# A change to a kernel

A Trainium2 kernel in raw Bass. Each change is traced through the code before it is run; then its result is given, and at the end why.

## The inputs

From the reference program:

~~~python
D_MODEL = 1024
BATCH = 1
SEQ = 512
DEPTH = 1
MEM_LEN = 256
A_HEADS = 8
A_HEAD_DIM = 64
A_WIDTH = A_HEADS * A_HEAD_DIM
MOBA_BLOCK = 256
MOBA_TOPK = 3
Q_BLOCK = 128
G_HEADS = 4
G_WIDTH = D_MODEL - A_WIDTH
G_HEAD_V = G_WIDTH // G_HEADS
G_KEY_WIDTH = G_WIDTH // 2
G_HEAD_K = G_KEY_WIDTH // G_HEADS
G_GATE_RANK = 16
G_GATE_NORM = 16.0
G_CHUNK = 64
MIX_WIDTH = A_WIDTH + G_WIDTH
IN_SPLITS = (A_WIDTH, A_WIDTH, A_WIDTH, G_KEY_WIDTH, G_KEY_WIDTH, G_WIDTH, G_GATE_RANK, G_WIDTH)
IN_COLS = 3 * A_WIDTH + 2 * G_KEY_WIDTH + G_WIDTH + G_GATE_RANK + G_WIDTH
X_HEADS = 4
X_HEAD_DIM = D_MODEL // X_HEADS
D_FF = 4 * D_MODEL
RP_BUCKETS = 32
RP_MAX_DIST = 128
EPS = 1e-6
GMLP_WIDTH = 512
GMLP_GROUPS = 4
GMLP_GROUP_DIM = GMLP_WIDTH // GMLP_GROUPS
CHUNK = 128
ATTN_PATTERNS = ((128, 1), (512, 4), (2048, 16))
N_ATTN_GROUPS = len(ATTN_PATTERNS)
HEADS_PER_GROUP = 4
HEAD_DIM = 128
ATTN_GROUP_WIDTH = HEADS_PER_GROUP * HEAD_DIM
ROPE_DIM = HEAD_DIM // 4
def setup_inputs(seed=0):
    out = dict(first_inputs(seed))
    for name, value in second_inputs(seed + 1).items():
        if name != "x":
            out[name + "_2"] = value
    return out
def setup_inputs(seed=0):
    import zlib
    import numpy as np
    out = dict(_drawn_inputs(seed))
    spreads = {}
    factors = {'norm_xattn': 8.0,
     'norm_mem': 6.001,
     'b_gate_2': 8.0,
     'ln_v_bias_2': 5.854,
     'norm_mlp': 3.855}
    for name, (base, spread) in spreads.items():
        noise = np.random.default_rng([zlib.crc32(name.encode()), seed]).standard_normal(out[name].shape)
        drawn = base * np.exp(spread * noise) if base else spread * noise
        out[name] = __import__('jax').numpy.asarray(drawn.astype(out[name].dtype))
    for name, factor in factors.items():
        out[name] = (out[name] * factor).astype(out[name].dtype)
    return out
~~~

## The kernel

This version passes the check below. Parts that the changes do not touch are left out, as marked.

~~~python
import math
from contextlib import ExitStack
from itertools import chain
import numpy as np
import concourse.bass as bass
from concourse import mybir
F32 = mybir.dt.float32
F32R = mybir.dt.float32r
I32 = mybir.dt.int32
ACT = mybir.ActivationFunctionType
ALU = mybir.AluOpType
AX = mybir.AxisListType
P = 128
T = 512
TT = T // P
D = 1024
KC = D // P
M = 256
MT = M // P
A_HEADS, A_DIM = 8, 64
# ... lines 21 to 25 left out
B_HEADS, B_DIM = 4, 128
PATTERNS = 3
RADIUS = 64
ROPE_DIM = 32
# ... lines 30 to 33 left out
LEVELS = (64, 32, 16, 8, 4, 2, 1)
# ... lines 35 to 76 left out
    def __init__(self, n, slot, source, load):
        self.n, self.slot, self.source, self.load = n, slot, source, load
class Step:
# ... lines 80 to 86 stand in the diff
        self.rows, self.half, self.bank, self.blk, self.mid = rows, half, bank, blk, mid
        self.first, self.splits = first, splits
        self.ready, self.qk_ready, self.after = ready, qk_ready, after
        self.tiles, self.gains, self.chunks, self.row, self.row_n = tiles, gains, chunks, row, row_n
        self.of = of
        self.fused = fused
        self.units, self.tiles_free, self.held = units, tiles_free, held
        self.roped, self.packed, self.rstd, self.xn, self.hi, self.xrows, self.smax, self.merged = (
            roped, packed, rstd, xn, hi, xrows, smax, merged)
        self.part, self.sum_a, self.sq = part, sum_a, sq
# ... lines 97 to 102 stand in the diff
    def __init__(self):
        self.items, self.body, self.open = [], None, []
        self.fills, self.counts = [0] * 8, {}
# ... lines 106 to 109 left out
        self.mine, self.coming = [], [self.unit(("first", t)) for t in range(4)]
# ... lines 111 to 121 left out
    def count(self, name, n):
        c = [self.counts.get(name, 0), 0]
        self.counts[name] = c[0] + n
        if self.body is not None:
            self.open.append((c, ("count", name)))
        return c
    def add(self, kind, banks=(), counts=(), **more):
        fields = dict(more)
        for name, n in dict(counts).items():
            fields[name] = self.count(name, n)
        st = Step(kind, list(banks), [self.fill(b) for b in banks], **fields)
        (self.items if self.body is None else self.body).append(st)
        return st
# ... lines 135 to 147 left out
    def units_of(self, g):
        out, first = [], self.n_units
# ... lines 150 to 177 left out
        elif kind in UNITS:
# ... lines 179 to 182 left out
        self.before = (list(self.fills), dict(self.counts), self.group, self.n_units, self.n_raw, self.n_down)
# ... lines 184 to 215 left out
    def bank_steps(self, out, major, src, rows=KC, banks=4, halves=1, ready=None, blk=0, mid=None, dst=None, p=None,
             after=None, fused=False, pairs=False, by_tile=False, halved=None, of=None, in_parts=False, banks_at=None):
# ... lines 218 to 224 left out
        steps = halves * banks
# ... lines 226 to 287 left out
    def products(self, dst, first=False):
# ... lines 289 to 299 left out
        held = self.count("lo_a", 7)
        for j in range(7):
# ... lines 302 to 309 left out
            yield self.add("product", banks, n=j, dst=dst, first=first, splits=splits,
                           units=[self.placed(self.mine[j])], held=held, of=ends, sum_a=sums, sq=squared)
        self.last_bank = 5
def at(count, turn, plus=0):
    value, growth = count
    if turn is None or growth == 0:
        return value + plus
    assert value + plus > 0
    return turn * growth + (value + plus)
SIDE = (4, 5, 6, 7)
CAUSAL = [(i, k) for i in range(TT) for k in range(i + 1)]
BAND = [(n // 2, (n + 1) // 2) for n in range(2 * TT - 1)]
OWN = [(i, i) for i in range(TT)]
SCORES = (3, 4, 5, 6, 7)
# ... lines 324 to 327 left out
def make_schedule():
    s = Schedule()
    s.applied, s.scaled_at, s.rstd_at, s.gained = [None] * TT, [None] * TT, {}, {}
# ... lines 331 to 338 left out
    def scale_by(src, tt):
        st = s.add("scale", counts={"rstd": 1, "xn": 1}, src=src, n=tt)
        if tt == 0:
            s.scaled = st.xn
    def scale(src, tt, at_):
        scale_rms(src, tt, at_)
        scale_by(src, tt)
# ... lines 346 to 352 stand in the diff
    def square(mode, tt, half, st, row_n):
# ... lines 354 to 362 stand in the diff
        st = s.add("moments", (), {"rstd": 1}, mode=mode, n=tt, yg=yg, mean=s.added["mix" if mode == "mix" else (mode, tt)])
        s.rstd_at[mode, tt] = st.rstd[0]
    def apply(mode, tt):
        counts = {"final": {"xn": 1}, "mix": {"xrows": 2}, "last": {}}[mode]
        from_psum = mode == "mix"
        st = s.add("apply", (), counts, mode=mode, n=tt, rstd=[s.rstd_at[mode, tt], 0],
                   made=None if from_psum else [s.gained[mode, tt], 0], ready=s.gained[mode, tt] if from_psum else None)
        s.applied[tt] = st.xrows
        s.scaled_at[tt] = st.xn
    def again(tt):
        made = [s.counts.get("sq_sum", 0), 0]
        guard(("again", tt), ("sq_sum", made), (tt, tt + 1), EPS)
        st = s.add("again", (), {"rstd": 1, "sq_sum": 2}, n=tt, xrows=s.applied[tt], mean=s.added["again", tt])
        s.rstd_at["again", tt] = st.rstd[0]
    def gain(tt):
        st = s.add("gain", (), {"xn": 2}, n=tt, rstd=[s.rstd_at["again", tt], 0])
# ... lines 379 to 381 left out
        st = s.add("turn2", (b, b + 1), mode=mode, n=tt, xn=s.scaled_at[tt])
        s.turned[tt] = st
        return filled_by(st)
    def turned(tt, sides=(0, 1), lowered_too=True):
# ... lines 386 to 389 left out
    def lowered(tt, sides=(0, 1)):
# ... lines 391 to 393 left out
        for tt in range(TT):
# ... lines 395 to 398 left out
    def all_out():
        return [(b, s.fills_of(b), 0) for b in range(8)]
# ... lines 401 to 403 left out
        def up(after=None):
            s.gemm("up", "T", "act", pairs=True, dst=dst, after=after)
        def down(first=False):
# ... lines 407 to 411 left out
        down(first=True)
# ... lines 413 to 420 left out
        up(after="fold")
        after_last()
        steps = s.bank_steps("add", "tok", "parts", rows=4, halves=2, dst=dst)
# ... lines 424 to 427 left out
        last(s.bank_steps("add", "tok", "act", rows=4, halves=2, dst=dst, by_tile=True))
    for tt in range(TT):
# ... lines 430 to 437 left out
    steps = s.bank_steps("vg", "tok", "act")
# ... lines 439 to 441 left out
    last = len(LEVELS)
    s.levels = {last: s.add("level", SIDE, n=last, qk_ready=qk_ready)}
    go(steps, 4)
    steps = chain(s.bank_steps("rg", "tok", "act"), s.bank_steps("qa", "T", "act"), s.bank_steps("ka", "T", "act"),
                  s.bank_steps("va", "tok", "act", banks_at=(0, 1, 2, 0)))
# ... lines 447 to 458 left out
    for tt in range(MT):
        scale("mem", tt, "mem")
    go(steps, 1)
    scored, turned_p, values = [], [], []
    def scores(p):
        scored.append(s.add("sa_qk", SCORES, {"smax": 7}, n=p))
# ... lines 465 to 471 stand in the diff
        s.add("sa_out", counts={"hi": 1}, n=p, of=values[p])
    def mem_turn(chunks, banks):
        st = s.add("mem_turn", banks, {"hi": len(chunks)}, chunks=chunks, xn=s.scaled)
        return [(st.banks[n // 2], st.fill[n // 2], 1) for n in range(len(chunks))]
# ... lines 476 to 485 left out
    steps = chain(s.bank_steps("kx", "T", "memT", ready=mem_ready, blk=0, banks_at=(0, 1, 0, 1)),
                  s.bank_steps("kx", "T", "memT", blk=1, banks_at=(0, 1, 0, 1)),
                  s.bank_steps("vx", "tok", "memT", banks=2, blk=0), s.bank_steps("vx", "tok", "memT", banks=2, blk=1))
    for p in range(1, A_HEADS // 2):
# ... lines 490 to 502 left out
        else:
            go(steps, 1)
            first = s.items.pop()
# ... lines 506 to 517 left out
    st = s.add("og_turn", (4, 5, 6, 7), {"hi": 4})
# ... lines 519 to 525 left out
    steps = s.bank_steps("qx", "T", "act", ready=act_ready, blk=0)
# ... lines 527 to 530 left out
    steps = s.bank_steps("qx", "T", "act", blk=1)
# ... lines 532 to 541 left out
    xo = s.ahead(s.bank_steps("add", "tok", "mid", dst="x", blk=0, in_parts=True))
# ... lines 543 to 557 left out
    tile_by_tile(s.bank_steps("add", "tok", "mid", dst="x", blk=1), lambda tt: scale("x", tt, "evac"))
# ... lines 559 to 561 left out
    roped = [None]
    def project(p, halved=None, of=None):
        for dst in ("q", "k"):
            yield from s.bank_steps("rope", "T", "act", halved=halved if dst == "q" else None, of=of, dst=dst, p=p, after=roped[0])
            roped[0] = s.add("rope", counts={"roped": 1, "packed": 0}, dst=dst, p=p).roped
    def first_end(steps):
        turned_at = [None] * TT
        for tt in range(TT):
            square("final", tt, 0, next(steps), 1)
# ... lines 571 to 576 stand in the diff
            s.add("split", splits_lo=coming[tt + 1:tt + 2])
            if tt >= 1:
                turned_at[tt - 1] = turn2("final", tt - 1)
            moments("final", tt)
            if tt >= 1:
                turned(tt - 1, lowered_too=False)
            if tt < 2:
                s.add("split", splits=coming[tt + 2:tt + 3], splits_lo=[])
        next(steps, None)
        of = []
        s.add("half", of=of, ready=turned_at[0] + turned_at[1], banks_of=(0, 3))
        lowered(2)
        apply("final", 3)
        turned_at[3] = turn2("final", 3)
        turned(3)
        s.add("half", of=of, ready=[], banks_of=(3, 4))
        s.add("row2", counts={"rstd": 1, "xrows": TT}, made=[s.gained["final", 0], 0])
        s.project0 = project(0, turned_at[2] + turned_at[3], of)
        go(s.project0, 4)
    s.gemm("up", "T", "act", ready=act_ready, pairs=True)
    run_mlp("x", lambda: s.add("load2", ready=all_out()), first_end)
    go(s.project0, 16)
    for p in range(PATTERNS):
        s.gemm("v2", "tok", "act", p=p)
        v_ready, mine = ready(), roped[0]
        qk_banks = lambda h: (4, 5) if p == 0 else (4 + h % 2,)
        t_banks = (4, 5) if p == 0 else (6,)
        steps = project(p + 1) if p + 1 < PATTERNS else s.bank_steps("v", "tok", "act")
        qk = s.add("bt_qk", qk_banks(0), {"smax": 1}, h=0, p=p, roped=mine)
        for h in range(B_HEADS):
            go(steps, 1)
            t = s.add("bt_t", t_banks, h=h, p=p, ready=filled_by(qk))
            early = p > 0 and h + 1 < B_HEADS
# ... lines 610 to 628 left out
    steps = s.bank_steps("gate", "T", "act", blk=0)
    go(steps, 4)
    s.add("ybsum", ready=attended)
    steps = s.bank_steps("gate", "T", "act", blk=1)
# ... lines 633 to 645 left out
    first = list(s.bank_steps("mix", "tok", "act", ready=merged_ready, blk=0))
    guard("mix", ("sq_mix", first[-1].yg), (4, 8), EPS)
    steps, turned_at = s.bank_steps("mix", "tok", "act", blk=1), []
    for tt in range(TT):
        st = next(steps)
# ... lines 651 to 661 left out
        if tt >= 1:
            turned(tt - 1, (1,))
        else:
            s.add("split", splits=[s.split_of(s.coming[3], s.early_free)])
    next(steps, None)
    of = []
    s.add("half", of=of, ready=turned_at[0] + turned_at[1], banks_of=(0, 2))
    turned_at.append(turn2("mix", 3))
    turned(3)
    s.add("half", of=of, ready=[], banks_of=(2, 4))
    s.add("park", ready=all_out()[4:])
    s.gemm("up", "T", "act", pairs=True, halved=turned_at[2] + turned_at[3], of=of)
    def second_end(steps):
        for tt in range(TT):
# ... lines 676 to 681 stand in the diff
        apply("last", 3)
    run_mlp("y", lambda: None, second_end)
    return s
def two_blocks(nc, a, out):
    s = make_schedule()
    with ExitStack() as ctx:
        def sem(name):
            return ctx.enter_context(nc.semaphore(name))
        slab_bytes = 212800 + 8 * 1024
        base = -(-nc.sbuf_base // 64) * 64
        ctx.enter_context(nc.sbuf_tensor("slab", [P, slab_bytes], mybir.dt.uint8, align_bytes=64))
        top = [0]
        KB = 1024
# ... lines 695 to 707 left out
        act_hi = place("act_hi", "act", [KC, T], F32R)
        act_lo = place("act_lo", "act", [KC, T], F32R, 16 * KB)
# ... lines 710 to 721 left out
        row = const("row", [D])
# ... lines 723 to 725 left out
        rstd = const("rstd", [16])
# ... lines 727 to 734 left out
        nmax = const("nmax", [A_HEADS, TT])
        den = const("den", [A_HEADS, TT])
        rden = const("rden", [A_HEADS, TT])
# ... lines 738 to 792 left out
        sq = place("sq", "v", [4, T])
# ... lines 794 to 826 left out
        gained = {"final": y, "mix": h_tok, "last": h_tok}
        psum = ctx.enter_context(nc.psum_tensor("banks", [P, 8, 512], F32))
        bias_dram = nc.dram_tensor("bias_dram", [A_HEADS, REL], F32).ap()
        skew_dram = nc.dram_tensor("skew_dram", [A_HEADS, P, REL], F32).ap()
        stat_dram = nc.dram_tensor("stat_dram", [PATTERNS, T, B_HEADS * 2], F32).ap()
# ... lines 832 to 835 left out
        raw_in = [sem(f"raw_in{n}") for n in range(RAW)]
        first_in = [sem(f"first_in{n}") for n in range(4)]
# ... lines 838 to 843 stand in the diff
        fold_made, parked, x_again = sem("fold_made"), sem("parked"), sem("x_again")
        sq_made = sem("sq_made")
        hi_a, lo_a, sum_a = sem("hi_a"), sem("lo_a"), sem("sum_a")
# ... lines 847 to 859 left out
        smax, shares_made, row_scored = sem("smax"), sem("shares_made"), sem("row_scored")
# ... lines 861 to 864 left out
        packed, roped = sem("packed"), sem("roped")
        row_in = sem("row_in")
# ... lines 867 to 872 left out
        merged = sem("merged")
        stored = sem("stored")
        yb_first = sem("yb_first")
        xg_first, xg_last = sem("xg_first"), sem("xg_last")
        row2_in, row3_in = sem("row2_in"), sem("row3_in")
        out_made = sem("out_made")
        sq_mix, sq_sum, mean_made = sem("sq_mix"), sem("sq_sum"), sem("mean_made")
# ... lines 880 to 897 left out
        def wait_ready(eng, ready, turn):
            for b, count, plus in ready:
                wait(eng, bank_free[b], at(count, turn, plus))
# ... lines 901 to 909 left out
        def col(name, n=0, rows=P):
            return cols[0:rows, COLS[name] + n:COLS[name] + n + 1]
# ... lines 912 to 953 left out
        block = ctx.enter_context(nc.Block())
# ... lines 955 to 1000 left out
        def _(pe):
# ... lines 1002 to 1064 left out
            def part_of(steps, h, ready, turn):
                pe.wait_ge(lo_w, at(steps[0].units[h][0], turn, 1))
                wait_ready(pe, ready, turn)
                for st in steps:
                    if h == 0:
                        begin(st.bank, st.fill[0], turn)
                    for k in (2 * h, 2 * h + 1):
                        mm = contract(st, k, h)
                    if h == 3:
                        mm.then_inc(bank_done[st.bank], 1)
            def half_of(steps, side, ready, turn):
                tokens = slice(2 * P * side, 2 * P * side + 2 * P)
                wait_ready(pe, ready, turn)
                for st in steps:
                    if side == 0:
                        begin(st.bank, st.fill[0], turn)
                    for k in range(st.rows):
                        if side == 0 and st.nth == 0 and k % 2 == 0:
                            pe.wait_ge(lo_w, at(st.units[k // 2][0], turn, 1))
                        mm = contract(st, k, k // 2, tokens)
                        if side == 1 and st.nth == TT - 1 and k in (1, 3, 5):
                            mm.then_inc(tile_done, 1)
                    if side == 1:
                        mm.then_inc(bank_done[st.bank], 1)
            def handle(st, turn):
                k = st.kind
                if k == "gemm":
                    gemm(st, turn)
                elif k == "part":
                    part_of(st.of, st.n, st.ready, turn)
                elif k == "half":
                    first, end = st.banks_of
                    half_of(st.of[first:end], 0, st.ready, turn)
                elif k == "turn2":
                    src = h_tok if st.mode == "final" else y
                    for g, b in enumerate(st.banks):
                        if g == 0 or st.mode == "mix":
                            pe.wait_ge(xn_made, at(st.xn, turn, g + 1))
                        begin(b, st.fill[g], turn)
                        for c in range(4):
                            mm = pe.transpose(psum[:, b, c * P:c * P + P], src[:, st.n, (4 * g + c) * P:(4 * g + c + 1) * P], ident[:])
                        mm.then_inc(bank_done[b], 1)
                elif k == "product":
                    unit, slot = st.units[0]
                    pe.wait_ge(lo_w, at(unit, turn, 1))
                    pe.wait_ge(lo_a, at(st.held, turn, st.n - 6))
                    for t, b in enumerate(st.banks):
                        begin(b, st.fill[t], turn)
                        for c in range(2):
                            mm = product(psum[:, b, :], [x_[:, st.n, c, t * P:t * P + P] for x_ in (a_hi, a_lo)],
# ... lines 1115 to 1121 stand in the diff
                                warm(24)
                                pe.wait_ge(ident_in, 16)
# ... lines 1124 to 1135 stand in the diff
                    begin(4, st.fill[0], turn)
                    pe.wait_ge(glr_lo, 1)
                    for c in range(KC):
                        mm = product(psum[:, 4, :], (g_hi[:, c, :], g_lo[:, c, :]), (act_hi[:, c, :], act_lo[:, c, :]),
                                     c == 0, c == KC - 1)
# ... lines 1141 to 1214 left out
                elif k == "mem_turn":
                    pe.wait_ge(xn_made, at(st.xn, turn, MT))
# ... lines 1217 to 1230 left out
                elif k == "sa_qk":
                    for n, (head, i, bank, c0) in enumerate(SCORE_PLACES):
# ... lines 1233 to 1239 left out
                        if (head, i) == (0, 1):
                            mm.then_inc(row_scored, 1)
                        if all(places[2] != bank for places in SCORE_PLACES[n + 1:]):
                            mm.then_inc(bank_done[b], 1)
                elif k == "sa_t":
# ... lines 1245 to 1252 stand in the diff
                        if n % 4 == 3:
                            mm.then_inc(bank_done[b], 1)
                elif k == "sa_pv":
# ... lines 1256 to 1266 left out
                elif k == "bt_t":
                    blocks, src = blocks_of(st.p), p_b(st)
# ... lines 1269 to 1360 left out
        def _(act):
# ... lines 1362 to 1441 left out
            def handle(st, turn):
# ... lines 1443 to 1488 left out
                elif k == "square":
# ... lines 1490 to 1498 left out
                    act.activation(waste[:, 0, part], y[:, tt, part], ACT.Square, scale=D ** -0.5, accum_out=halves[st.half]
                                   ).then_inc(sq_sum, 1)
                    act.wait_ge(sq_sum, at(st.sq_sum, turn, 1))
                elif k == "moments":
                    tt = st.n
                    one = lambda t_, n: t_[:, n + tt:n + tt + 1]
                    if st.mode == "mix":
                        act.wait_ge(sq_mix, at(st.yg, turn, 1))
                    act.wait_ge(mean_made, at(st.mean, turn, 1))
                    first = one(sumsq, 4)
                    if st.mode == "final":
                        first = one(sumsq, 12)
                        then(act.activation(first, one(sumsq, 0), ACT.Identity, scale=EPS, bias=one(sumsq, 4)))
                    then(act.activation(one(lnv, 0), one(sumsq, 8), ACT.Ln, bias=first))
                    act.activation(one(rstd, 0), one(lnv, 0), ACT.Exp, scale=-0.5).then_inc(rstd_made, 1)
                elif k == "row2":
                    then(act.activation(lnv[:, 4:8], sumsq[:, 0:4], ACT.Ln, bias=eps[:, 0:1]))
                    act.activation(rstd[:, 4:8], lnv[:, 4:8], ACT.Exp, scale=-0.5).then_inc(rstd_made, 1)
                elif k == "again":
                    tt = st.n
                    halves = [sumsq[:, tt:tt + 1], sumsq[:, 12 + tt:13 + tt]]
                    for half in range(2):
                        act.wait_ge(x_rows, at(st.xrows, turn, half + 1))
                        part = slice(512 * half, 512 * half + 512)
                        act.activation(waste[:, 1, part], x[:, tt, part], ACT.Square, scale=D ** -0.5, accum_out=halves[half]
                                       ).then_inc(sq_sum, 1)
                    act.wait_ge(sq_sum, at(st.sq_sum, turn, 2))
                    act.wait_ge(mean_made, at(st.mean, turn, 1))
                    then(act.activation(lnv[:, 4 + tt:5 + tt], halves[1], ACT.Ln, bias=halves[0]))
                    act.activation(rstd[:, 4 + tt:5 + tt], lnv[:, 4 + tt:5 + tt], ACT.Exp, scale=-0.5).then_inc(rstd_made, 1)
                elif k == "turned":
                    g = st.half
                    b = st.of.banks[g]
                    act.wait_ge(bank_done[b], at(st.of.fill[g], turn, 1))
                    act.activation(act_hi[:, 4 * g:4 * g + 4, st.n * P:st.n * P + P], psum[:, b, :].rearrange("q (c t) -> q c t", c=4),
# ... lines 1534 to 1543 stand in the diff
                        act.activation(ex_g[:, pair, :], psum[:, 5 + pair, :], ACT.Abs, bias=col("b_gate", pair)
                                       ).then_inc(gate_abs, 1)
                    act.wait_ge(gate_abs, 2)
                    then(act.activation(ex_g[:], ex_g[:], ACT.Exp, scale=-1.0))
                    act.activation(ex_g[:], ex_g[:], ACT.Ln, bias=1.0).then_inc(gate_log, 1)
                    act.wait_ge(lev_diff, 2)
                    act.activation(ex_g[:], ex_g[:], ACT.Exp, scale=1.0 / G_NORM).then_inc(lev_exp, 1)
                elif k == "level":
                    n = st.n + 2 if st.n < len(LEVELS) else 1
                    if n < len(LEVELS):
                        act.wait_ge(lev_diff, 2 * n + 2)
                        act.activation(ex_g[:], ex_g[:], ACT.Exp, scale=1.0 / G_NORM).then_inc(lev_exp, 1)
                elif k == "farprep":
                    act.wait_ge(cum_made, 2)
                    then(act.activation(q_far[:], cum[:], ACT.Exp, scale=1.0 / G_NORM))
                    last = cum[:].rearrange("q c (t n) -> q c t n", t=TT)[:, :, :, P - 1]
                    then(act.activation(decay[:], last, ACT.Exp, scale=1.0 / G_NORM))
                    act.wait_ge(far_diff, TT * 2)
                    act.activation(k_far[:], k_far[:], ACT.Exp, scale=1.0 / G_NORM).then_inc(far_exp, 1)
                elif k == "k_turn":
                    b = st.banks[0]
                    act.wait_ge(bank_done[b], at(st.fill[0], turn, 1))
                    act.activation(k_tok[:, 0:2].rearrange("q j p d -> q (j p d)"), psum[:, b, :], ACT.Copy).then_inc(bank_free[b], 1)
# ... lines 1567 to 1585 left out
                elif k == "sa_qk":
                    for head, i, bank, c0, upto in ((0, 3, 0, 0, 1), (1, 3, 2, 0, 2), (0, 2, 1, 0, 4), (0, 0, 1, 3 * P, 4),
# ... lines 1588 to 1590 left out
                        ins = act.activation(p_a[h % 4][:, n * P:(n + i + 1) * P], psum[:, b, c0:c0 + P * (i + 1)], ACT.Exp,
# ... lines 1592 to 1661 left out
        def _(dve):
# ... lines 1663 to 1742 left out
            def handle(st, turn):
                k = st.kind
                if k == "start":
                    split(st, turn)
                    if st.n == 1:
                        dve.wait_ge(glr_hi, 1)
                        dve.tensor_tensor(g_lo[:, :, 0:G_RANK], g_raw[:], g_hi[:, :, 0:G_RANK], ALU.subtract).then_inc(glr_lo, 1)
# ... lines 1750 to 1773 left out
                        dve.wait_ge(parked, 16)
                elif k == "scale":
                    src, dst = (mem, memn) if st.src == "mem" else (x, y)
# ... lines 1777 to 1782 stand in the diff
                    src = x if st.mode == "final" else y
                    dve.tensor_tensor(gained[st.mode][:, st.n, 512:D], src[:, st.n, 512:D], row[:, 512:D], ALU.mult).then_inc(xg_last, 1)
                    dve.wait_ge(xg_last, at(st.made, turn, 1))
                elif k == "apply":
                    tt, xg = st.n, gained[st.mode]
                    r = rstd[:, tt:tt + 1]
                    dve.wait_ge(rstd_made, at(st.rstd, turn, 1))
                    if st.mode == "mix":
                        wait_ready(dve, st.ready, turn)
                    else:
                        dve.wait_ge(xg_first, at(st.made, turn, 1))
                    if st.mode == "final":
                        dve.wait_ge(row2_in, 16)
                        dve.scalar_tensor_tensor(h_tok[:, tt, :], xg[:, tt, :], r, row2[:], ALU.mult, ALU.mult).then_inc(xn_made, 1)
                    elif st.mode == "mix":
# ... lines 1798 to 1802 left out
                        dve.wait_ge(x_rows, at(st.xrows, turn, 2))
# ... lines 1804 to 1809 left out
                elif k == "guard":
                    signal, count = st.made
                    dve.wait_ge({"sq_sum": sq_sum, "sq_mix": sq_mix}[signal], at(count, turn, 1))
                    mean = sumsq[:, st.chunks[0]:st.chunks[1]]
                    dve.tensor_scalar(mean, mean, st.half, None, ALU.add).then_inc(mean_made, 1)
                elif k == "gain":
                    tt = st.n
                    dve.wait_ge(rstd_made, at(st.rstd, turn, 1))
# ... lines 1818 to 1822 left out
                elif k == "lowered":
                    g = st.half
                    b = st.of.banks[g]
                    dve.wait_ge(hi_made, at(st.made, turn, 1))
                    part = (slice(None), slice(4 * g, 4 * g + 4), slice(st.n * P, st.n * P + P))
                    dve.tensor_tensor(act_lo[part], psum[:, b, :].rearrange("q (c t) -> q c t", c=4), act_hi[part], ALU.subtract
# ... lines 1829 to 1838 stand in the diff
                    dve.wait_ge(bias_out, 16)
                    dve.tensor_copy(glr_t[:], psum[0:G_RANK, 4, :]).then_inc(bank_free[4], 1)
                elif k == "gate":
                    for pair in range(2):
                        dve.wait_ge(gate_abs, pair + 1)
                        ins = dve.tensor_scalar(lev[0][:, pair, :], psum[:, 5 + pair, :], col("b_gate", pair), 0.0, ALU.add, ALU.min)
                        ins.then_inc(bank_free[5 + pair], 1)
# ... lines 1846 to 1849 left out
                    for pair in range(2):
                        for tt in range(TT):
                            part = slice(tt * P, tt * P + P)
                            ins = dve.tensor_tensor_scan(cum[:, pair, part], lev[0][:, pair, part], lev[0][:, pair, part], 0.0,
                                                         ALU.add, ALU.bypass)
                        ins.then_inc(cum_made, 1)
# ... lines 1856 to 1894 left out
                elif k == "state":
# ... lines 1896 to 1898 left out
                    for j in range(TT - 1):
                        for pair, b in enumerate(st.banks):
                            for kind in range(2):
# ... lines 1902 to 1905 left out
                                else:
                                    ins = dve.scalar_tensor_tensor(new, state[rows, j - 1, pair, kind, :], decay[rows, pair, j:j + 1], found,
# ... lines 1908 to 1912 left out
                elif k == "glaout":
# ... lines 1914 to 1918 left out
                    for i in range(TT):
# ... lines 1920 to 1922 left out
                        for h in range(G_HEADS):
                            part = sg[:, i, h * P:h * P + P]
                            ins = dve.scalar_tensor_tensor(part, psum[:, SIDE[i], h * P:h * P + P], rstd[:, 4 * i + h:4 * i + h + 1], part,
                                                           ALU.mult, ALU.mult)
                        ins.then_inc(bank_free[SIDE[i]], 1)
                elif k == "mem_turn":
                    for n, c in enumerate(st.chunks):
                        b = st.banks[n // 2]
                        if n % 2 == 0:
                            dve.wait_ge(hi_made, at(st.hi, turn, n + 2))
                        ins = dve.scalar_tensor_tensor(mem_lo[:, c, :], psum[:, b, n % 2 * M:n % 2 * M + M], col("norm_mem", c), mem_hi[:, c, :],
                                                       ALU.mult, ALU.subtract)
                        if n % 2 == 1:
                            ins.then_inc(bank_free[b], 1)
                elif k == "og_turn":
                    for c, b in enumerate(st.banks):
                        dve.wait_ge(hi_made, at(st.hi, turn, c + 1))
                        dve.scalar_tensor_tensor(mid_lo[1][:, c, :], psum[:, b, :], col("g_norm"), mid_hi[1][:, c, :], ALU.mult, ALU.subtract
                                                 ).then_inc(bank_free[b], 1)
                elif k == "sa_qk":
                    if st.n == 0:
                        dve.wait_ge(near_in, 16)
                    for head, i, bank, c0 in ((0, 3, 0, 0), (1, 3, 2, 0), (0, 2, 1, 0), (0, 0, 1, 3 * P), (1, 2, 3, 0), (1, 0, 3, 3 * P)):
                        b, end, h = st.banks[bank], c0 + P * (i + 1), 2 * st.n + head
# ... lines 1947 to 1949 left out
                        dve.tensor_reduce(nmax[:, h, i:i + 1], psum[:, b, c0:end], AX.X, ALU.max, negate=True).then_inc(smax, 1)
# ... lines 1951 to 1954 left out
                    dve.tensor_reduce(nmax[:, both, 1], pair, AX.X, ALU.max, negate=True).then_inc(smax, 1)
                elif k == "sa_scale":
                    both = slice(2 * st.n, 2 * st.n + 2)
                    wait_ready(dve, st.ready, turn)
                    then(dve.reciprocal(rden[:, both, :], den[:, both, :]))
                    for h in (2 * st.n, 2 * st.n + 1):
# ... lines 1961 to 1968 stand in the diff
                elif k == "bt_t":
                    dst = pt_b(st)
# ... lines 1971 to 1974 left out
                elif k == "ca_qk":
# ... lines 1976 to 1980 left out
                    dve.wait_ge(max_x, at(st.nmax, turn, 1))
                    dve.wait_ge(rstd_made, at(st.rstd, turn, 1))
                    dve.tensor_tensor(nmax[:, st.h, :], nmax[:, st.h, :], rstd[:, 0:TT], ALU.mult).then_inc(smax, 1)
# ... lines 1984 to 1986 left out
                    dve.tensor_tensor(p_x[st.h][:], p_x[st.h][:], each(rden[:, st.h, :], M), ALU.mult).then_inc(px_made, 1)
                elif k == "ca_t":
                    for mt, b in enumerate(st.banks):
                        dve.wait_ge(hi_made, at(st.hi, turn, mt + 1))
                        dve.tensor_tensor(pt_x_lo[st.h][:, mt, :], psum[:, b, :], pt_x[st.h][:, mt, :], ALU.subtract).then_inc(bank_free[b], 1)
                elif k == "ca_pv":
                    for e in range(2):
                        b, c = st.banks[e], 2 * st.h + e
                        dve.wait_ge(hi_made, at(st.hi, turn, e + 1))
                        dve.tensor_tensor(mid_lo[c // 4][:, c % 4, :], psum[:, b, :], mid_hi[c // 4][:, c % 4, :], ALU.subtract
                                          ).then_inc(bank_free[b], 1)
                elif k == "rope":
                    dve.wait_ge(packed, at(st.packed, turn))
# ... lines 2000 to 2005 left out
                    for h in range(B_HEADS):
                        rows = slice(ROPE_DIM * h, ROPE_DIM * h + ROPE_DIM)
                        ins = dve.tensor_tensor(per_pattern(qk_b[st.dst][st.p][0:ROPE_DIM, h, :], st.p), natural(pack[rows, :], st.p),
                                                natural(turned[rows, :], st.p), ALU.add)
                    ins.then_inc(roped, 1)
                elif k == "bt_qk":
                    if st.p == 0 and st.h == 0:
                        dve.wait_ge(x_rows, TT)
                    if st.p == 0:
                        for i, lo, w in BAND_PLACES:
# ... lines 2016 to 2019 left out
                            ins = dve.tensor_reduce(mden[:, st.p, i, st.h, 0:1], rows, AX.X, ALU.max, negate=True)
# ... lines 2021 to 2089 left out
        def _(pool):
# ... lines 2091 to 2102 left out
            def handle(st, turn):
# ... lines 2104 to 2177 left out
                    wait_ready(pool, st.ready, turn)
                    pool.dma_start(x_dram, x[:].rearrange("q t d -> q (t d)")).then_inc(parked, 16)
                elif k == "unpark" and st.dst == "y":
# ... lines 2181 to 2193 stand in the diff
                            wait_ready(pool, st.ready, turn)
                        else:
                            pool.wait_ge(xg_first, at(st.made, turn, 1))
                            pool.wait_ge(xg_last, at(st.made, turn, 1))
                        if st.mode == "final":
# ... lines 2199 to 2201 left out
                elif k == "row2":
                    for tt in range(TT):
                        pool.wait_ge(rstd_made, at(st.rstd, turn, 1))
                        pool.wait_ge(xg_first, at(st.made, turn, tt + 1))
                        pool.wait_ge(xg_last, at(st.made, turn, tt + 1))
                        pool.tensor_scalar(x[:, tt, :], y[:, tt, :], rstd[:, 4 + tt:5 + tt], None, ALU.mult).then_inc(x_rows, 1)
# ... lines 2208 to 2213 left out
                elif k == "ybsum":
                    pool.wait_ge(wide_in[0], 16)
                    wait_ready(pool, st.ready, turn)
                    pool.tensor_tensor(u_b[0][:], u_b[0][:], wide[0][:].rearrange("q t h -> q h t"), ALU.mult).then_inc(yb_first, 1)
                elif k == "stats":
                    wait_ready(pool, st.ready, turn)
                    src, dst = mden[:, st.p].rearrange("q t h s -> q t (h s)"), stat_dram[st.p]
                    if st.p == 0:
                        pool.dma_start(dst.rearrange("(t q) v -> q t v", t=TT), src).then_inc(stat_out, 16)
                    else:
                        pool.dma_start(dst.rearrange("(m r) v -> m r v", r=4), src).then_inc(stat_out, 16)
# ... lines 2225 to 2264 left out
    half = ROPE_DIM // 2
# ... lines 2266 to 2282 left out
    tiles = []
    for name, r0, rows, c0, n in GROUPS:
# ... lines 2285 to 2311 left out
~~~

## The check

Each version is built for the chip and then run in the instruction-level simulator with its race detector on. The run must end, and the outputs must be finite and agree with the reference within bounds. A version can fail by a data race, a semaphore race, a deadlock, NaN or inf, wrong values, a read of memory that it has not written, or a refusal by the build. The simulator fills memory that was never written with NaN and refuses most reads of bytes that still belong to an earlier tile.

## Change 1, to the kernel above

~~~diff
--- before.py
+++ after.py
@@ -80,7 +80,7 @@
     def __init__(self, kind, banks, fill, *, n=0, h=0, p=None, out=None, major=None, src=None, dst=None, rows=KC,
                  half=0, first=False, splits=(), ready=None, bank=0, blk=0, mid=None,
                  after=None, tiles=TT, gains=(), chunks=(), row=None, row_n=0, qk_ready=None,
-                 of=None, fused=(), units=(), tiles_free=(), held=None, roped=None, packed=None, rstd=None, xn=None, hi=None, xrows=None, smax=None, merged=None, nmax=None, part=None, sum_a=None, sq=None, nth=0, halved=False, mode=None, made=None, splits_lo=None, yg=None, banks_of=(0, TT), mean=None, sq_sum=None):
+                 of=None, fused=(), units=(), tiles_free=(), held=None, roped=None, packed=None, rstd=None, xn=None, hi=None, xrows=None, smax=None, merged=None, nmax=None, part=None, sum_a=None, sq=None, nth=0, halved=False, mode=None, made=None, splits_lo=None, yg=None, banks_of=(0, TT), mean=None, sq_sum=None, early=None):
         self.kind, self.banks, self.fill = kind, banks, fill
         self.n, self.h, self.p = n, h, p
         self.out, self.major, self.src, self.dst = out, major, src, dst
@@ -97,6 +97,7 @@
         self.nth, self.halved, self.mode, self.made = nth, halved, mode, made
         self.yg, self.banks_of = yg, banks_of
         self.mean, self.sq_sum = mean, sq_sum
+        self.early = early
         self.nmax = nmax
         self.splits_lo = splits if splits_lo is None else splits_lo
 class Schedule:
@@ -346,7 +347,9 @@
     def transposed(tiles, gains, dst, src, of=None):
         chunks = [4, 5, 6, 7, 0, 1, 2, 3] if src == "mix" else list(range(KC))
         st = s.add("turn", range(KC), {"hi": KC}, tiles=tiles, gains=gains, dst=dst, src=src, chunks=chunks,
-                   ready=all_out() if src == "mix" else None, of=of)
+                   ready=all_out() if src == "mix" else None, of=of, early=None)
+        if of != "opening" and tiles == TT:
+            st.early = s.count("early", 1)
         return [(chunks.index(c), st.fill[chunks.index(c)], 1) for c in range(KC)]
     def norm(gain, dst, tiles=TT, of=None):
         return transposed(tiles, [gain] * KC, dst, s.scaled, of)
@@ -354,9 +357,13 @@
         made = s.count(("xg_first", "xg_last")[half], 1)
         s.gained[mode, tt] = made[0]
         sq = s.add("square", counts={"sq_sum": 1}, mode=mode, n=tt, half=half, row_n=row_n, made=made, ready=[(st.bank, st.fill[0], 1)])
-        if half == 1:
+        if half == 0:
+            s.first_ready = sq.ready
+        else:
             guard((mode, tt), ("sq_sum", s.first_half), (4 + tt, 5 + tt), EPS * EPS if mode == "final" else EPS)
         s.first_half = sq.sq_sum
+    def first_product(mode, tt, row_n):
+        s.add("first_product", mode=mode, n=tt, row_n=row_n, ready=s.first_ready)
     def guard(what, of, cols_of, plus):
         s.added[what] = s.add("guard", counts={"mean": 1}, made=of, chunks=cols_of, half=plus).mean
     def moments(mode, tt, yg=None):
@@ -465,7 +472,7 @@
     def shares(p):
         s.add("sa_scale", n=p, ready=filled_by(scored[p]))
     def weights(p):
-        turned_p.append(s.add("sa_t", SCORES, n=p, held=s.count("shares_t", 2)))
+        turned_p.append(s.add("sa_t", SCORES, n=p, held=s.count("shares_t", 2 * TT)))
     def heads(p):
         values.append(s.add("sa_pv", (2,), n=p, ready=filled_by(turned_p[p])))
     def sa_out(p):
@@ -571,6 +578,7 @@
             coming = [s.split_of(u, s.early_free) for u in s.coming]
             if tt >= 1:
                 apply("final", tt - 1)
+            first_product("final", tt, 1)
             if tt >= 2:
                 lowered(tt - 2)
             square("final", tt, 1, next(steps), 1)
@@ -676,6 +684,7 @@
             square("last", tt, 0, next(steps), 5)
             if tt >= 1:
                 apply("last", tt - 1)
+            first_product("last", tt, 5)
             square("last", tt, 1, next(steps), 5)
             moments("last", tt)
         next(steps, None)
@@ -838,6 +847,7 @@
         hi_w = sem("hi_w")
         lo_w = sem("lo_w")
         hi_made = sem("hi_made")
+        early_turned, early_hi, early_lo = sem("early_turned"), sem("early_hi"), sem("early_lo")
         down_in = [sem(f"down_in{n}") for n in range(4)]
         sum_w = sem("sum_w")
         tile_done = sem("tile_done")
@@ -1115,7 +1125,10 @@
                                          [x_[:, slot, c * 512:c * 512 + 512] for x_ in (w_hi, w_lo)], c == 0, c == 1)
                         mm.then_inc(bank_done[b], 1)
                 elif k == "turn":
-                    in_turn = lambda tt: (0, 1, 2, 4, 5, 6, 7, 3) if tt == 0 else range(KC)
+                    def in_turn(tt):
+                        if tt == 0:
+                            return (0, 1, 2, 4, 5, 6, 7, 3)
+                        return (1, 2, 3, 4, 0, 5, 6, 7) if st.early is not None and tt == st.tiles - 1 else range(KC)
                     for n, tt in [(n, tt) for tt in range(st.tiles) for n in in_turn(tt)]:
                         if st.of == "opening" and n == 0:
                             if tt == 0:
@@ -1124,12 +1137,16 @@
                         c = st.chunks[n]
                         if tt == 0:
                             begin(n, st.fill[n], turn)
-                        if n == 0 and st.of in (None, "opening"):
+                        if n == in_turn(tt)[0] and st.of in (None, "opening"):
                             pe.wait_ge(xn_made, at(st.src, turn, tt + 1))
-                        elif n == 0:
+                        elif n == in_turn(tt)[0]:
                             wait_ready(pe, st.of[tt:tt + 1], turn)
+                        if st.early is not None and (n, tt) == (0, st.tiles - 1):
+                            pe.wait_ge(early_lo, at(st.early, turn, 1))
                         rows = y if st.of in (None, "opening") else x
                         mm = pe.transpose(psum[:, n, tt * P:tt * P + P], rows[:, tt, c * P:c * P + P], ident[:])
+                        if st.early is not None and (n, tt) == (0, st.tiles - 2):
+                            mm.then_inc(early_turned, 1)
                         if tt == st.tiles - 1:
                             mm.then_inc(bank_done[n], 1)
                 elif k == "glr":
@@ -1245,8 +1262,9 @@
                     for n in range(2 * len(CAUSAL)):
                         head, block = divmod(n, len(CAUSAL))
                         b = st.banks[n // 4]
-                        if block == 0:
-                            pe.wait_ge(shares_made, at(st.held, turn, head + 1))
+                        i, j = CAUSAL[block]
+                        if j == 0:
+                            pe.wait_ge(shares_made, at(st.held, turn, head * TT + i + 1))
                         if n % 4 == 0:
                             begin(b, st.fill[n // 4], turn)
                         mm = pe.transpose(psum[:, b, n % 4 * P:n % 4 * P + P], p_a[(2 * st.n + head) % 4][:, block * P:block * P + P], ident[:])
@@ -1534,10 +1552,15 @@
                                    ACT.Copy).then_inc(hi_made, 1)
                 elif k == "turn":
                     act.wait_ge(cols_in, 16)
+                    if st.early is not None:
+                        c = st.chunks[0]
+                        act.wait_ge(early_turned, at(st.early, turn, 1))
+                        act.activation(act_hi[:, c, 0:T - P], psum[:, 0, 0:T - P], ACT.Copy, scale=col(st.gains[c], c)
+                                       ).then_inc(early_hi, 1)
                     for n_c, c in enumerate(st.chunks):
-                        b, n = n_c, P * st.tiles
+                        b, part = n_c, slice(T - P if n_c == 0 and st.early is not None else 0, P * st.tiles)
                         wait(act, bank_done[b], at(st.fill[n_c], turn, 1))
-                        act.activation(act_hi[:, c, :], psum[:, b, 0:n], ACT.Copy, scale=col(st.gains[c], c)).then_inc(hi_made, 1)
+                        act.activation(act_hi[:, c, part], psum[:, b, part], ACT.Copy, scale=col(st.gains[c], c)).then_inc(hi_made, 1)
                 elif k == "gate":
                     for pair in range(2):
                         act.wait_ge(bank_done[5 + pair], at(st.fill[pair], turn, 1))
@@ -1777,6 +1800,13 @@
                     tt = st.n
                     dve.wait_ge(rstd_made, at(st.rstd, turn, 1))
                     dve.tensor_scalar(dst[:, tt, :], src[:, tt, :], rstd[:, tt:tt + 1], None, ALU.mult).then_inc(xn_made, 1)
+                elif k == "first_product":
+                    wait_ready(dve, st.ready, turn)
+                    dve.wait_ge(row_in, 16 * st.row_n)
+                    if st.mode == "final":
+                        dve.wait_ge(fold_made, 1)
+                    src = x if st.mode == "final" else y
+                    dve.tensor_tensor(gained[st.mode][:, st.n, 0:512], src[:, st.n, 0:512], row[:, 0:512], ALU.mult).then_inc(xg_first, 1)
                 elif k == "square" and st.half == 1:
                     wait_ready(dve, st.ready, turn)
                     dve.wait_ge(row_in, 16 * st.row_n)
@@ -1829,10 +1859,15 @@
                                       ).then_inc(bank_free[b], 1)
                 elif k == "turn":
                     dve.wait_ge(cols_in, 16)
+                    if st.early is not None:
+                        c, part = st.chunks[0], slice(0, T - P)
+                        dve.wait_ge(early_hi, at(st.early, turn, 1))
+                        dve.scalar_tensor_tensor(act_lo[:, c, part], psum[:, 0, part], col(st.gains[c], c), act_hi[:, c, part], ALU.mult,
+                                                 ALU.subtract).then_inc(early_lo, 1)
                     for n_c, c in enumerate(st.chunks):
-                        b, n = n_c, P * st.tiles
+                        b, part = n_c, slice(T - P if n_c == 0 and st.early is not None else 0, P * st.tiles)
                         dve.wait_ge(hi_made, at(st.hi, turn, n_c + 1))
-                        dve.scalar_tensor_tensor(act_lo[:, c, :], psum[:, b, 0:n], col(st.gains[c], c), act_hi[:, c, :], ALU.mult,
+                        dve.scalar_tensor_tensor(act_lo[:, c, part], psum[:, b, part], col(st.gains[c], c), act_hi[:, c, part], ALU.mult,
                                                  ALU.subtract).then_inc(bank_free[b], 1)
                 elif k == "glr":
                     dve.wait_ge(bank_done[4], at(st.fill[0], turn, 1))
@@ -1961,8 +1996,7 @@
                         for i in range(TT):
                             n = CAUSAL.index((i, 0))
                             part = p_a[h % 4][:, n * P:(n + i + 1) * P]
-                            ins = dve.tensor_scalar(part, part, rden[:, h, i:i + 1], None, ALU.mult)
-                        ins.then_inc(shares_made, 1)
+                            dve.tensor_scalar(part, part, rden[:, h, i:i + 1], None, ALU.mult).then_inc(shares_made, 1)
                 elif k == "sa_out":
                     dve.wait_ge(hi_made, at(st.hi, turn, 1))
                     dve.tensor_tensor(mid_lo[0][:, st.n, :], psum[:, 2, :], mid_hi[0][:, st.n, :], ALU.subtract).then_inc(bank_free[2], 1)
@@ -2181,13 +2215,6 @@
                     pool.wait_ge(fold_made, 2)
                     wait_ready(pool, st.ready[0:1], turn)
                     pool.dma_start(x[:].rearrange("q t d -> q (t d)"), x_dram).then_inc(x_again, 16)
-                elif k == "square" and st.half == 0:
-                    wait_ready(pool, st.ready, turn)
-                    pool.wait_ge(row_in, 16 * st.row_n)
-                    if st.mode == "final":
-                        pool.wait_ge(fold_made, 1)
-                    src = x if st.mode == "final" else y
-                    pool.tensor_tensor(gained[st.mode][:, st.n, 0:512], src[:, st.n, 0:512], row[:, 0:512], ALU.mult).then_inc(xg_first, 1)
                 elif k == "apply":
                     if st.n == TT - 1 and st.mode != "last":
                         if st.mode == "mix":
~~~

### Trace

1. The hunks, in order.
- `Step`: field `early`, default None.
- `transposed`: a full-size turn that is not the opening gets `st.early = s.count("early", 1)`.
- `square`: keeps `s.first_ready`; new `first_product` step, called in `first_end` and `second_end`.
- `weights`: the `shares_t` count goes from 2 to `2 * TT` = 8 per pair.
- Three new semaphores: `early_turned`, `early_hi`, `early_lo`.
- PE `turn`: last tile goes in order 1,2,3,4,0,5,6,7, with an `early_lo` wait before bank 0 and an `early_turned` increment at (0, tile 2).
- PE `sa_t`: a wait per causal row.
- ACT and DVE `turn`: bank 0 is split into columns 0:384 and 384:512 of `act_hi` / `act_lo`.
- DVE: gains the first-half product with `xg_first`; Pool loses it.
- DVE `sa_scale`: four increments of `shares_made` per head.

2. Turn on PE, by hand. Tile 0 runs 0,1,2,4,5,6,7,3; each bank gets `begin`. Tile 1 runs 0..7. Tile 2 runs 0..7; its n=0 transpose fills bank 0 columns 256:384 and increments `early_turned`. Tile 3 starts at n=1, and `n == in_turn(tt)[0]` moves the `xn_made` wait, plus 4, to n=1. If that wait had stayed on n=0, four transposes would read an unwritten tile; it did not stay. The `st.of` branch moves equally. With tiles=2, or the opening, `early` is None and the first index is still 0.

3. Is there a PSUM collision on bank 0? ACT reads 0:384 after `early_turned`. PE meanwhile writes banks 1..7 of tile 2 and 1..4 of tile 3. PE's next bank 0 write follows `pe.wait_ge(early_lo, ...)`. DVE reads bank 0 only after `early_hi`, which ACT's read carries, and DVE's own read carries `early_lo`. The three accesses to the bank therefore form a chain. The Trainium skill's PSUM page makes any two engines on one bank and quadrant an error, even at different columns; the chain satisfies that rule.

4. Is there a cycle? PE waits for DVE early, DVE for ACT early, ACT for PE tile 2. PE tile 2 needs `xn_made` of tiles 0..2, made by `scale` steps that DVE meets before the turn. Tile 3's `scale` also precedes the turn step in DVE order, so PE's n=1 wait is not blocked behind DVE's early wait. After that ACT waits `bank_done[0]`, which PE gives at n=0 of tile 3 after `early_lo`, with no dependence on ACT's later part. No cycle.

5. Do the counts agree? `hi_made` still increments eight times, first for columns 384:512 of chunk 0; DVE waits `n_c + 1`. `bank_free[0]` still increments once. `early` grows by one per early turn and each engine increments its semaphore once there, so the k-th turn waits for k. `count` also registers a growth when a body is open, and `at` uses it like the other fields. A turn handled by `chunks` beginning with 4 uses `c = st.chunks[0]` in both early halves, matching bank 0.

6. Is `act_hi` overwritten while someone still reads it? Formerly ACT wrote after `bank_done[0]` of tile 3; now after a tile 2 transpose. Earlier PE matmuls that read act complete before it, since the skill's TensorE page states that matmuls complete in program order. Earlier DVE reads of act precede the `scale` of tile 2 on DVE, whose `xn_made` PE took. `act_lo` is written by DVE after `early_hi`, which follows the same PE point. The other tenants of the "act" region are among lines left out. No printed line shows one read between tile 2 and tile 3.

7. Do consumers see both pieces? A consumer waits for `bank_free[0]`. The increment is on DVE's last piece; PE itself already waited for `early_lo`, so the early `act_lo` is complete, and `early_hi` orders the early `act_hi` before it. The slices 0:384 and 384:512 cover 512. Both inputs of the DVE instruction have one PSUM tensor and one SBUF tensor, both starting at partition 0, so the operands are legal.

8. First product, values. `square(..., 0, ...)` keeps the `made` count of `xg_first`, while `first_product` makes exactly one increment per tile. For final, tile 0 gives 1 and tile 3 gives 4. For last, the numbers go on to 8. Pool's block was the only printed producer and it is gone, so there is no double increment. `s.first_ready` is taken before half 1 replaces anything, because the half 1 branch does not set it.

9. Waits that went with Pool's block: the bank ready wait, `row_in`, `fold_made`. All three reappear on DVE with the same values. Pool later reads `y` in `row2`. `row2` prints `xg_first` and `xg_last` waits with `tt + 1`; `apply` for final prints both as well. Pool's overwrite of `x[:, tt, :]` in `row2` therefore follows DVE's read of `x`. DVE's own read of `gained` in `apply` still waits `xg_first`, so the same-engine write followed by read has its semaphore. The reload of `row` is in lines left out.

10. Can DVE stall at the new place? In iteration tt, DVE meets `apply(tt-1)`, then `first_product(tt)`, then `lowered(tt-2)`. `apply(tt-1)` needs ACT's `moments(tt-1)`, which needs `guard(tt-1)`, already passed on DVE. `first_product(tt)` needs the half 0 evacuation, issued earlier in schedule order. ACT's `square(tt, 0)` can then proceed; if it waits `xg_first`, that comes without ACT's square being needed by DVE. `lowered(tt-2)` needs ACT's `turned(tt-2)`, placed in iteration tt-1. For tile 0 there is neither apply nor lowered. `fold_made` at 1 is needed earlier in the old Pool order as well; its producer line is left out, and DVE's half 1 product already wrote the other half of `y` at this stage.

11. Last mode: source `y`, destination `h_tok`, `row_in` at 80. DVE already writes `h_tok[:, n, 512:D]` there. `mix` takes its gained entry from bank readiness, `guard("mix", ("sq_mix", ...))`, and needs no first product in the printed lines.

12. Shares. Per pair, DVE increments after each (head, i): 8. PE waits `head * TT + i + 1` at j=0: head 0 gives 1,2,3,4, head 1 gives 5,6,7,8. Block (1,0) starts at n=1, and DVE's part for i=1 covers blocks 1..2, exactly those transposed under the wait. Block (3,0) covers 6..9. Pair 3 starts from 24 and ends at 32. Bank 2 of the five holds n=8..11, crossing heads; its `begin` is still at n%4 == 0. PE now starts while DVE scales later rows, but in disjoint columns of `p_a`, and DVE scaling reads no PSUM. Every printed wait on `shares_made` uses the new total.

13. Weighing. No certain fault appears. The riskiest access is the early ACT/DVE read of bank 0 beside PE's last tile; `pe.wait_ge(early_lo, at(st.early, turn, 1))` closes it. Remaining doubt lies in aliases of the act region and in the `row` reload, both unprinted. The forecast is a pass.

Verdict before the run: it passes the check (chance of passing: 83 in 100).

### Result

The version passed the check. It also gave the right result on a Trainium2 chip.

## Why change 1 passed

A near version failed with a data race:

~~~text
PsumBankConflict: PSUM bank conflict (core 0): Activation READ(banks) and the earlier PE WRITE(banks) both use PSUM bank 0, partitions 0-31, and nothing orders them: the earlier instruction is PE instruction #1556 and engine Activation is only synchronized with PE instructions through #1548.
Prior Instruction I-2564 :  PE Matmult wait:S[bank_free3]>=16 out=[dt.float32@banks_set+384:[[4096, 128], [1, 128]]] in=[dt.float32@ident_61_set:[[128, 128], [1, 128]], dt.float32@x_tok_49_set+3072:[[4096, 128], [1, 128]]] start_tensor_calc=True stop_tensor_calc=True is_transpose=True tile_size=(128, 128) tile_position=(0, 0)  update:S[bank_done0]++1
[cut]
~~~

From that version to this one (the hunks that bear on the fault; 11 others are left out):

~~~diff
--- before.py
+++ after.py
@@ -843,5 +848,5 @@
         lo_w = sem("lo_w")
         hi_made = sem("hi_made")
-        early_turned, early_hi = sem("early_turned"), sem("early_hi")
+        early_turned, early_hi, early_lo = sem("early_turned"), sem("early_hi"), sem("early_lo")
         down_in = [sem(f"down_in{n}") for n in range(4)]
         sum_w = sem("sum_w")
@@ -1121,5 +1126,8 @@
                         mm.then_inc(bank_done[b], 1)
                 elif k == "turn":
-                    in_turn = lambda tt: (0, 1, 2, 4, 5, 6, 7, 3) if tt == 0 else range(KC)
+                    def in_turn(tt):
+                        if tt == 0:
+                            return (0, 1, 2, 4, 5, 6, 7, 3)
+                        return (1, 2, 3, 4, 0, 5, 6, 7) if st.early is not None and tt == st.tiles - 1 else range(KC)
                     for n, tt in [(n, tt) for tt in range(st.tiles) for n in in_turn(tt)]:
                         if st.of == "opening" and n == 0:
@@ -1130,8 +1138,10 @@
                         if tt == 0:
                             begin(n, st.fill[n], turn)
-                        if n == 0 and st.of in (None, "opening"):
+                        if n == in_turn(tt)[0] and st.of in (None, "opening"):
                             pe.wait_ge(xn_made, at(st.src, turn, tt + 1))
-                        elif n == 0:
+                        elif n == in_turn(tt)[0]:
                             wait_ready(pe, st.of[tt:tt + 1], turn)
+                        if st.early is not None and (n, tt) == (0, st.tiles - 1):
+                            pe.wait_ge(early_lo, at(st.early, turn, 1))
                         rows = y if st.of in (None, "opening") else x
                         mm = pe.transpose(psum[:, n, tt * P:tt * P + P], rows[:, tt, c * P:c * P + P], ident[:])
@@ -1847,5 +1864,5 @@
                         dve.wait_ge(early_hi, at(st.early, turn, 1))
                         dve.scalar_tensor_tensor(act_lo[:, c, part], psum[:, 0, part], col(st.gains[c], c), act_hi[:, c, part], ALU.mult,
-                                                 ALU.subtract)
+                                                 ALU.subtract).then_inc(early_lo, 1)
                     for n_c, c in enumerate(st.chunks):
                         b, part = n_c, slice(T - P if n_c == 0 and st.early is not None else 0, P * st.tiles)
~~~

The easiest place to break is the early read of PSUM bank 0 in `turn`. ACT reads columns 0 to 383 once `early_turned` fires on tile 2's transpose, and DVE reads them after `early_hi`. PE still has to write columns 384 to 511 of the same bank for tile 3. The line that keeps this right is `pe.wait_ge(early_lo, at(st.early, turn, 1))` before that write. `early_lo` is incremented by DVE's early instruction, which itself follows ACT's read, so one wait covers both readers.

The near version had no `early_lo`, and its tile 3 began at n = 0. Its message names that write: output `banks_set+384`, input `x_tok_49_set+3072` (3 × 1024, tile 3), update `bank_done0`. The ACT read is the early one: ACT's later read of bank 0 waits for `bank_done[0]`, which this very write increments. ACT was synchronised through PE #1548, and the conflicting write is #1556, eight instructions later. That matches tile 2's n = 0 followed by seven more transposes.

Disjoint columns do not help. The PSUM skill page and the message both treat accesses by two engines to one bank and quadrant as needing an order. The new order 1, 2, 3, 4, 0 only puts four transposes ahead of the wait; the semaphore supplies the order. The near version was not run on a chip.

The trace in hindsight. The forecast was right, and step 3 decided it by the real cause. Step 4's "PE tile 2 needs `xn_made` of tiles 0..2" is false for turns with a list in `st.of`: they use `wait_ready` and read `x`, as the message's `bank_free3` wait shows. Step 6's "whose `xn_made` PE took" fails for the same turns. Step 10's "DVE's half 1 product already wrote the other half of `y` at this stage" is false for tile 0, where `first_product` comes before `square("final", tt, 1, ...)`. The `act` aliases, the `row` reload and the maker of `fold_made` rested on left-out lines. The simulator pass settles them for the checker, and the chip run gave a right result.

To carry over. When a reader is let into a PSUM bank before its last tile is written, check that the writer waits for every early reader before it returns to that bank, whichever columns it writes.
